# A change to a kernel

A Trainium2 kernel in raw Bass. Each change is traced through the code before it is run; then its result is given, and at the end why.

## The inputs

From the reference program:

~~~python
D_MODEL = 1024
BATCH = 1
SEQ = 512
DEPTH = 1
ROPE_THETA = 500000.0
NORM_EPS = 1e-6
BLOCK_Q = 128
MLA_HEADS = 8
MLA_NOPE_DIM = 64
MLA_ROPE_DIM = 32
MLA_QK_DIM = MLA_NOPE_DIM + MLA_ROPE_DIM
MLA_V_DIM = 64
MLA_Q_RANK = 384
MLA_KV_RANK = 256
MLA_WIDTH = MLA_HEADS * MLA_V_DIM
DIFF_HEADS = 4
DIFF_HEAD_DIM = 64
DIFF_V_DIM = 2 * DIFF_HEAD_DIM
DIFF_ROT_DIM = DIFF_HEAD_DIM // 4
DIFF_QK_WIDTH = DIFF_HEADS * 2 * DIFF_HEAD_DIM
DIFF_WIDTH = DIFF_HEADS * DIFF_V_DIM
N_BRANCHES = 2
IN_SIZES = (MLA_Q_RANK, MLA_KV_RANK, MLA_ROPE_DIM, DIFF_QK_WIDTH, DIFF_QK_WIDTH, DIFF_WIDTH, N_BRANCHES * D_MODEL)
IN_WIDTH = MLA_Q_RANK + MLA_KV_RANK + MLA_ROPE_DIM + 2 * DIFF_QK_WIDTH + DIFF_WIDTH + N_BRANCHES * D_MODEL
FFN_HIDDEN = ((-(-8 * D_MODEL // 3) + 255) // 256) * 256
CHUNK = 64
EPS = 1e-6
ATT_HEADS = 16
ATT_KV_HEADS = 2
HEAD_DIM = 64
ATT_GROUP = ATT_HEADS // ATT_KV_HEADS
ATT_WIDTH = ATT_HEADS * HEAD_DIM
KV_WIDTH = ATT_KV_HEADS * HEAD_DIM
def setup_inputs(seed=0):
    out = dict(first_inputs(seed))
    for name, value in second_inputs(seed + 1).items():
        if name != "x":
            out[name + "_2"] = value
    return out
def setup_inputs(seed=0):
    import zlib
    import numpy as np
    out = dict(_drawn_inputs(seed))
    spreads = {}
    factors = {'norm_mix_g': 3.063,
     'b_gate': 3.195,
     'mla_q_norm_g': 8.0,
     'mla_kv_norm_g': 8.0,
     'diff_lambda_k1': 8.0,
     'diff_lambda_q2': 8.0,
     'diff_subln_g': 6.647,
     'norm_ffn_g': 3.972,
     'norm_final_g': 2.842,
     'norm_g_2': 3.021,
     'b_merge_2': 24.562,
     'att_sinks_2': 64.0,
     'sg_b_2': 2.905,
     'sg_ln_g_2': 8.0,
     'sg_ln_b_2': 29.666}
    for name, (base, spread) in spreads.items():
        noise = np.random.default_rng([zlib.crc32(name.encode()), seed]).standard_normal(out[name].shape)
        drawn = base * np.exp(spread * noise) if base else spread * noise
        out[name] = __import__('jax').numpy.asarray(drawn.astype(out[name].dtype))
    for name, factor in factors.items():
        out[name] = (out[name] * factor).astype(out[name].dtype)
    return out
~~~

## The kernel

This version passes the check below. Parts that the changes do not touch are left out, as marked.

~~~python
import math
from contextlib import ExitStack
import concourse.bass as bass
from concourse import mybir
ALU = mybir.AluOpType
ACT = mybir.ActivationFunctionType
AX = mybir.AxisListType
F32 = mybir.dt.float32
F32R = mybir.dt.float32r
I32 = mybir.dt.int32
P = 128
S = 512
TT = S // P
D = 1024
KD = D // P
# ... lines 16 to 18 left out
MH, MN, MR, MV = 8, 64, 32, 64
MQ = MN + MR
QR, KVR = 384, 256
LAT = QR + KVR + MR
DH, DD, DV = 4, 64, 128
# ... lines 24 to 26 left out
AH, AG, AD = 16, 2, 64
# ... lines 28 to 30 left out
ROW0 = {}
# ... lines 32 to 39 stand in the diff
_u = 0
for _n, _c in COUNTS:
    U0[_n] = _u
# ... lines 43 to 48 left out
for _n, _c in COUNTS:
    for _i in range(_c):
# ... lines 51 to 57 left out
        elif _at == _per - 1:
            for _b in range(4):
                FULL[_g + _b // 2, _b % 2] = ("first", _first + _b + 1) if _b < 3 else ("used", len(GROUP))
            _first, _g = _first + 3, _g + 2
def group_of(u):
# ... lines 63 to 93 stand in the diff
    return 2 * (g - sum(a < g for a in ACT_FREED)) + m + 1
# ... lines 95 to 101 left out
def build(nc, A):
    with ExitStack() as ctx:
        def sem(name):
            return ctx.enter_context(nc.semaphore(name))
        def sems(names):
            return [sem(n) for n in names.split()]
        def keep(name, shape, dt=F32):
            return ctx.enter_context(nc.sbuf_tensor(name, shape, dt))
        def overlay(*tensors):
            with ExitStack() as sub:
                return [sub.enter_context(nc.sbuf_tensor(n, s, d)) for n, s, d in tensors]
# ... lines 113 to 123 left out
        assert NROWS <= 64
# ... lines 125 to 156 stand in the diff
        with ExitStack() as b2:
            def b2keep(name, shape, dt=F32):
                return b2.enter_context(nc.sbuf_tensor(name, shape, dt))
            def b2share(*tensors):
                with ExitStack() as sub:
                    return [sub.enter_context(nc.sbuf_tensor(n, s, d)) for n, s, d in tensors]
# ... lines 163 to 177 left out
        ps_s = ctx.enter_context(nc.psum_tensor("ps_s", [P, 2, S], F32))
        ps_t = ctx.enter_context(nc.psum_tensor("ps_t", [P, S], F32))
# ... lines 180 to 200 left out
        first_bank_full, bank_free, bank_free_act = sems("first_bank_full bank_free bank_free_act")
# ... lines 202 to 208 left out
        dve_chain, act_chain, pool_chain = sems("dve_chain act_chain pool_chain")
        (norm_squared, rstd_made, norm_scaled, norm_scaled_act, norm_turned, norm_hi, norm_lo) = sems(
            "norm_squared rstd_made norm_scaled norm_scaled_act norm_turned norm_hi norm_lo")
        angle_ready, sincos_made, lam_summed, lam_exp = sems("angle_ready sincos_made lam_summed lam_exp")
# ... lines 213 to 218 stand in the diff
         diff_rinv_made) = sems(
            "diff_s_full diff_max_made diff_exp_made diff_p_ready diff_t_full diff_pt_made diff_pv_done "
            "diff_rinv_made")
        (o_copied, o_squared, diff_rstd_made, o_scaled, o_turned, od_hi_made, od_made) = sems(
            "o_copied o_squared diff_rstd_made o_scaled o_turned od_hi_made od_made")
        merged, merged_hi, merged_lo, h_hi_made, h_lo_made = sems("merged merged_hi merged_lo h_hi_made h_lo_made")
# ... lines 225 to 241 left out
        wbm, wbd, wout = chunks(A["w_branch_mla"]), chunks(A["w_branch_diff"]), chunks(A["w_out"])
# ... lines 243 to 246 left out
        def unit_source(u):
# ... lines 248 to 260 left out
            if name in ("out", "wo"):
# ... lines 262 to 268 stand in the diff
            if name == "qn":
# ... lines 270 to 274 left out
            if name == "mv":
                return ukv[:, :, :, MN:MN + MV], 2, 512
# ... lines 277 to 284 stand in the diff
                m = {"att": wao, "sgo": wso}[name]
                return m[:, :, c0:c0 + w], 8, w
# ... lines 287 to 291 left out
        def _(sp):
# ... lines 293 to 300 left out
            def straight(u):
                if u >= 2:
                    sp.wait_ge(w_lo_made, u - 1)
                load(u, u % 2, *unit_source(u))
# ... lines 305 to 356 left out
                sp.dma_start(ov[:, t, :], res[:, t, :]).then_inc(out_written, 16)
# ... lines 358 to 364 stand in the diff
            pool.memset(ident[:, :], 1.0).then_inc(pool_chain, 1)
            pool.memset(tmp[:, 0, 0:P], 0.0).then_inc(pool_chain, 1)
            pool.memset(tmp[:, 1, :], 0.0).then_inc(pool_chain, 1)
# ... lines 368 to 380 left out
            G = nc.gpsimd
            linked = [4]
            def linked_after(ins):
# ... lines 384 to 389 stand in the diff
                linked_after(G.tensor_scalar(v, diff_ssq, 1.0 / DV, EPS, ALU.mult, ALU.add))
                if hd:
                    pool.wait_ge(o_scaled, TT * hd)
# ... lines 393 to 404 left out
        def _(act):
            def hi(u):
                s = u % 2
                src, k, w = unit_source(u)
                act.wait_ge(w_landed[s], landed_count(u))
                if u >= 2:
                    act.wait_ge(w_used, u - 1)
                nc.scalar.activation(w_hi[:, s, 0:k * w], stage[:, s, 0:k * w], ACT.Copy).then_inc(w_hi_made, 1)
            def bank(u, b):
                g, m = group_of(u) + b // 2, b % 2
                by, count = FULL[g, m]
                if by == "first":
                    act.wait_ge(first_bank_full, count)
                else:
                    act.wait_ge(w_used, count)
                return ps_mm[:, 2 * (g % 2) + m, :]
            def hi_half(u, h):
                s = u % 2
                src, k, w = unit_source(u)
                act.wait_ge(w_landed[s], landed_count(u))
                if u >= 2:
                    act.wait_ge(w_used, u - 1)
                n = k * w // 2
                ins = nc.scalar.activation(w_hi[:, s, h * n:(h + 1) * n], stage[:, s, h * n:(h + 1) * n], ACT.Copy)
                if h:
                    ins.then_inc(w_hi_made, 1)
            def squares(src, out, acc, signal):
                nc.scalar.activation(out, src, ACT.Square, accum_out=acc).then_inc(signal, 1)
            def norm_hi_chunk(row, base, k):
                act.wait_ge(norm_turned, base + k + 1)
                nc.scalar.activation(act_hi[:, k, :], side_bank(k), ACT.Copy,
                                     scale=col[:, ROW0[row] + k:ROW0[row] + k + 1]).then_inc(norm_hi, 1)
            def norm_hi_chunks(row, base):
# ... lines 438 to 445 stand in the diff
                                         ).then_inc(signal, 1)
# ... lines 447 to 479 left out
            act.wait_ge(bank_free, freed(2, 1))
            for t in range(TT):
                squares(lat[:, t, 0:QR], tmp[:, 0, 0:QR], ssq[:, t:t + 1], lat_squared)
# ... lines 483 to 510 stand in the diff
                    dst, i, scale = (qm, v - U0["qn"], MQ ** -0.5) if v < U0["qp"] else (km, v - U0["kn"], 1.0)
                    for m in range(2):
                        nc.scalar.activation(dst[0:MN, 4 * i + 2 * m + 1, :], bank(v, m)[MN:P, :],
                                             ACT.Copy, scale=scale).then_inc(nope_kept, 1)
                if v == U0["kn"] + 1 or v == U0["mv"]:
# ... lines 516 to 523 stand in the diff
                    nc.scalar.activation(om_hi[rr, h // 2, :], ps_o[rr, :], ACT.Copy).then_inc(o_hi_made, 1)
                if LAG <= p < NP + LAG:
# ... lines 526 to 540 left out
                                         accum_out=rsum[:, p % 4:p % 4 + 1]).then_inc(exp_made, 1)
# ... lines 542 to 554 stand in the diff
                if 0 <= hd < DH and r == 0:
                    act.wait_ge(diff_pv_done, 4 * hd + 4)
                    act.wait_ge(diff_rinv_made, hd + 1)
                    if hd:
                        act.wait_ge(o_turned, hd)
                    for t in range(TT):
                        c = 4 * (hd % 2) + t
                        nc.scalar.activation(o_sb[:, t * P:(t + 1) * P], ps_o[:, t * P:(t + 1) * P], ACT.Copy,
# ... lines 563 to 569 stand in the diff
                    q = p - LAG
# ... lines 571 to 587 left out
                if 0 <= hd < DH and r == 0:
# ... lines 589 to 596 stand in the diff
                if c >= 0:
                    act.wait_ge(merged, c + 1)
                    nc.scalar.activation(act_hi[:, c, :], gates[:, c, :], ACT.Copy, scale=0.5).then_inc(merged_hi, 1)
# ... lines 600 to 663 left out
            def z_bank(u, m):
                if u > U0["zs"]:
                    act.wait_ge(bank_free, freed(u - 1, m))
                nc.scalar.activation(tmp[:, m, :], bank(u, m), ACT.Tanh, scale=0.5
                                     ).then_inc(z_tanh, 1)
# ... lines 669 to 679 left out
            for p in range(WIN_STEPS + 1):
# ... lines 681 to 702 left out
                                             ).then_inc(win_exp_made, 1)
# ... lines 704 to 714 stand in the diff
                for m in range(2):
                    c = 2 * i + m
                    act.wait_ge(bank_free, freed(u - 1, m))
# ... lines 718 to 773 left out
        def _(dve):
# ... lines 775 to 782 left out
            def lo(u):
                s = u % 2
                src, k, w = unit_source(u)
                dve.wait_ge(w_hi_made, u + 1)
                V.tensor_tensor(w_lo[:, s, 0:k * w], stage[:, s, 0:k * w], w_hi[:, s, 0:k * w].bitcast(F32),
                                ALU.subtract).then_inc(w_lo_made, 1)
            def lo_half(u, h):
                s = u % 2
                src, k, w = unit_source(u)
                dve.wait_ge(w_hi_made, u + 1)
                n = k * w // 2
                ins = V.tensor_tensor(w_lo[:, s, h * n:(h + 1) * n], stage[:, s, h * n:(h + 1) * n],
                                      w_hi[:, s, h * n:(h + 1) * n].bitcast(F32), ALU.subtract)
                if h:
                    ins.then_inc(w_lo_made, 1)
            def bank(u, b):
                g, m = group_of(u) + b // 2, b % 2
                by, count = FULL[g, m]
                if by == "first":
                    dve.wait_ge(first_bank_full, count)
                else:
                    dve.wait_ge(w_used, count)
                return ps_mm[:, 2 * (g % 2) + m, :]
            def rsqrt_of(n, made=None, c0=0):
# ... lines 807 to 809 left out
                for step in range(3):
                    after(link(V.tensor_tensor(t, y, y, ALU.mult)))
                    after(link(V.scalar_tensor_tensor(out=t, in0=t, scalar=-0.5, in1=v, op0=ALU.mult, op1=ALU.mult)))
                    ins = V.scalar_tensor_tensor(out=y, in0=t, scalar=1.5, in1=y, op0=ALU.add, op1=ALU.mult)
# ... lines 814 to 863 left out
            for k in range(KD):
                dve.wait_ge(norm_hi, k + 1)
                if k < 4:
                    cc = slice(512 * k, 512 * k + 512)
                    ins = V.tensor_tensor(w_lo[:, 0, cc], stage[:, 0, cc], w_hi[:, 0, cc].bitcast(F32), ALU.subtract)
# ... lines 869 to 923 left out
            for t in range(TT):
                V.tensor_scalar(lat[:, t, 0:QR], lat[:, t, 0:QR], rstd[:, t:t + 1], None, ALU.mult
# ... lines 926 to 932 stand in the diff
                V.scalar_tensor_tensor(out=lt_lo[:, i, :], in0=side_bank(i), scalar=col[:, row:row + 1],
                                       in1=lt_hi[:, i, :].bitcast(F32), op0=ALU.mult, op1=ALU.subtract
# ... lines 935 to 941 stand in the diff
            t = tmp[rr, 1, :]
            after(link(V.stream_shuffle(t, src, swap16)))
            after(link(V.tensor_tensor(t, t, rope_m[rr, 1, :], ALU.mult)))
            after(link(V.tensor_tensor(tmp[rr, 0, :], src, rope_m[rr, 0, :], ALU.mult)))
# ... lines 946 to 952 stand in the diff
                t = tmp[:, m, :]
                c0 = link(V.stream_shuffle(t, src, swap))
                V.scalar_tensor_tensor(out=dst, in0=src, scalar=scale, in1=tab[:, 0, :], op0=ALU.mult, op1=ALU.mult
                                       ).then_inc(bank_free, 1)
                after(c0)
                after(link(V.scalar_tensor_tensor(out=t, in0=t, scalar=scale, in1=tab[:, 1, :], op0=ALU.mult,
                                                  op1=ALU.mult)))
                dve.wait_ge(bank_free, freed(u, m))
                if signal is not None:
                    V.tensor_tensor(dst, dst, t, ALU.add).then_inc(signal, 1)
                    dve.wait_ge(signal, count)
                else:
                    after(link(V.tensor_tensor(dst, dst, t, ALU.add)))
            for u in range(U0["qn"], U0["mv"]):
                if u != U0["kn"]:
                    lo(u + 1)
                for m in range(2):
# ... lines 970 to 975 left out
                    if u < U0["qp"]:
                        i = u - U0["qn"]
                        dve.wait_ge(nope_kept, 2 * i + m + 1)
                        V.tensor_scalar(qm[0:MN, 4 * i + 2 * m, :], src[0:MN, :], MQ ** -0.5, None, ALU.mult
                                        ).then_inc(bank_free, 1)
                    else:
                        i = u - U0["kn"]
                        dve.wait_ge(nope_kept, 4 + 2 * i + m + 1)
# ... lines 984 to 989 stand in the diff
                    n = P * (p % 4 + 1)
                    b = p % 4
                    dve.wait_ge(s_full, p + 1)
# ... lines 993 to 1002 left out
                if 1 <= p <= NP:
# ... lines 1004 to 1008 left out
# ... lines 1009 to 1040 stand in the diff
                    for e in range(2):
# ... lines 1042 to 1061 left out
                if 0 <= hd < DH and r == 2:
                    dve.wait_ge(diff_rstd_made, hd + 1)
# ... lines 1064 to 1079 stand in the diff
                                           ).then_inc(merged_lo, 1)
# ... lines 1081 to 1159 left out
            def z_bank(u, m, c, n):
                dve.wait_ge(z_tanh, n + 1)
                V.scalar_tensor_tensor(out=gu[:, c, :], in0=tmp[:, m, :], scalar=1.0, in1=bank(u, m), op0=ALU.add,
                                       op1=ALU.mult).then_inc(bank_free, 1)
# ... lines 1164 to 1188 left out
            for p in range(WIN_STEPS + 2):
# ... lines 1190 to 1221 left out
                if p >= LAG + 1 and (p - LAG - 1) % 4 == 3 and p - LAG - 1 < NP:
                    g8 = (p - LAG - 1) // 4
                    dve.wait_ge(win_pv_done, 4 * g8 + 4)
# ... lines 1225 to 1235 stand in the diff
                for m in range(2):
# ... lines 1237 to 1319 left out
        def _(pe):
# ... lines 1321 to 1392 left out
            acts_x = (act_hi, act_lo)
            def straight(u, kind, acts, a=0, b=None, chunk_waits=None, w_by_chunk=False):
                src, k, w = unit_source(u)
                g = group_of(u)
# ... lines 1397 to 1408 stand in the diff
                             start=True, stop=True)
# ... lines 1410 to 1430 left out
            turn_chunks(x_sc, 1, 0)
# ... lines 1432 to 1439 stand in the diff
                    pe.wait_ge(lat_lo, i - 3)
                for t in range(TT):
                    if i < 5:
                        ins = T.transpose(side_bank(i)[:, t * P:(t + 1) * P], lat[:, t, i * P:(i + 1) * P], ident[:, :])
# ... lines 1444 to 1451 stand in the diff
            for i in range(3):
                straight(U0["qn"] + i, "F", lat_q)
# ... lines 1454 to 1459 left out
            for p in range(MLA_STEPS):
# ... lines 1461 to 1472 left out
                if q >= 0:
# ... lines 1474 to 1476 left out
                        pe.wait_ge(pt_made, q)
# ... lines 1478 to 1484 stand in the diff
                        pe.wait_ge(bank_free, freed(U0["mv"], 3))
# ... lines 1486 to 1488 left out
                    rr = slice((h % 2) * MV, (h % 2) * MV + MV)
                    for j in range(t + 1):
# ... lines 1491 to 1500 stand in the diff
            NP = 4 * DH
            for p in range(DIFF_STEPS):
                if p < NP:
                    h, t = p // 4, p % 4
                    n = P * (t + 1)
# ... lines 1506 to 1513 stand in the diff
                if 0 <= q < NP:
# ... lines 1515 to 1518 left out
                    if q >= 7 and (q - 7) % 4 == 0:
                        pe.wait_ge(od_made, (q - 7) // 4 + 1)
# ... lines 1521 to 1527 stand in the diff
                    if t == 0 and h:
# ... lines 1529 to 1533 left out
                if q >= 6 and (q - 6) % 4 == 0:
                    hd = (q - 6) // 4
                    pe.wait_ge(o_scaled, 4 * hd + 4)
                    pe.wait_ge(diff_pt_made, min(q + 1, NP))
                    for t in range(TT):
# ... lines 1539 to 1545 stand in the diff
            turn_chunks(n_sc, 2, KD)
            uf = U0["ffn"]
            gf = group_of(uf)
            for h in range(2):
                unit(uf + h, (uf + h) % 2, (gf + h) % 2, lambda m: bank_due(gf + h, m), "F", 8, 256, acts_x,
                     chunk_waits=(norm_lo, KD) if h == 0 else None)
# ... lines 1552 to 1585 left out
            for p in range(WIN_STEPS):
# ... lines 1587 to 1605 left out
                if 0 <= q < NP:
# ... lines 1607 to 1613 left out
                    for e in range(2):
                        for kb in range(0 if q // 8 else 1, 2):
# ... lines 1616 to 1622 stand in the diff
                    pe.wait_ge(win_pt_made, min(q + 1, NP))
# ... lines 1624 to 1697 left out
~~~

## The check

Each version is built for the chip and then run in the instruction-level simulator with its race detector on. The run must end, and the outputs must be finite and agree with the reference within bounds. A version can fail by a data race, a semaphore race, a deadlock, NaN or inf, wrong values, a read of memory that it has not written, or a refusal by the build. The simulator fills memory that was never written with NaN and refuses most reads of bytes that still belong to an earlier tile.

## Change 1, to the kernel above

~~~diff
--- before.py
+++ after.py
@@ -32,8 +32,8 @@
 for _n, _c in ROWS:
     ROW0[_n] = sum(c for _, c in ROWS[:len(ROW0)])
 NROWS = sum(c for _, c in ROWS)
-COUNTS = [("lat", 3), ("gate_a", 4), ("qn", 2), ("qp", 1), ("kn", 2), ("mv", 1), ("gate_b", 4), ("dq", 2), ("dk", 2),
-          ("dv", 2), ("mrg_m", 4), ("mrg_d", 4), ("out", 4), ("ffn", 22), ("down", 12),
+COUNTS = [("lat", 3), ("dv", 2), ("qn", 2), ("qp", 1), ("kn", 2), ("mv", 1), ("dk", 2), ("dq", 2),
+          ("gate_m", 8), ("gate_b", 4), ("mrg_d", 4), ("out", 4), ("ffn", 22), ("down", 12),
           ("q2", 4), ("kv2", 1), ("za", 4), ("zs", 4), ("u2", 4), ("vs", 4), ("ga", 4), ("att", 4), ("gs", 4),
           ("sgo", 4), ("wo", 4)]
 U0 = {}
@@ -63,31 +63,39 @@
     return GROUP[u]
 def window_head(i, e):
     return 4 * (i // 2) + i % 2 + 2 * e
-ACT_FREED = ([group_of(U0[n]) + i for n in ("gate_a", "gate_b") for i in range(4)]
+ACT_FREED = ([group_of(U0[n]) + i for n in ("dk", "dq") for i in range(2)]
+             + [group_of(U0["gate_m"]) + 2 * i for i in range(4)]
+             + [group_of(U0["gate_b"]) + i for i in range(4)]
              + [group_of(U0["ffn"]) + 2 * j for j in range(KF // 2)]
              + [group_of(U0[n]) + i for n in ("za", "ga", "gs") for i in range(4)])
 LAG = 3
 class Stream:
-    def __init__(self, name, units, per, weights):
-        self.name, self.per = name, per
-        self.cuts = [units * per * sum(weights[:p]) // sum(weights) for p in range(len(weights) + 1)]
+    def __init__(self, first, per, weights):
+        self.first, self.per = first, per
+        total, begins = sum(per), [sum(per[:i]) for i in range(len(per))]
+        self.cuts = [total * sum(weights[:p]) // sum(weights) for p in range(len(weights) + 1)]
         def step_of(n):
             return next(p for p in range(len(weights)) if self.cuts[p + 1] > n)
+        self.begins = begins
         self.banks = {}
         self.starts = {}
-        for i in range(units):
-            self.starts[step_of(i * per)] = U0[name] + i
+        for i, (n0, n) in enumerate(zip(begins, per)):
+            self.starts.setdefault(step_of(n0), []).append(first + i)
             for m in range(2):
-                self.banks.setdefault(step_of(i * per + (m + 1) * per // 2 - 1) + 1, []).append((i, m))
+                self.banks.setdefault(step_of(n0 + (m + 1) * n // 2 - 1) + 1, []).append((first + i, m))
     def started(self, p):
-        return self.starts.get(p)
+        return self.starts.get(p, ())
+    def pieces(self, p):
+        a, b = self.cuts[p], self.cuts[p + 1]
+        return [(self.first + i, max(a, n0) - n0, min(b, n0 + n) - n0)
+                for i, (n0, n) in enumerate(zip(self.begins, self.per)) if a < b and n0 < b and a < n0 + n]
 MLA_STEPS = 4 * MH + LAG
-MLA_STREAM = Stream("gate_b", 4, 48, [0, 0, 1] + [2] * (MLA_STEPS - 3))
+MLA_STREAM = Stream(U0["dk"], [48] * 4, [0, 0, 1] + [2] * (MLA_STEPS - 3))
 DIFF_STEPS = 4 * DH + LAG + 4
-DIFF_STREAM = Stream("mrg_m", 4, 24, [2] * 4 * DH + [3] * LAG + [4, 4, 4, 0])
+DIFF_STREAM = Stream(U0["gate_m"] + 1, [24, 48, 24, 48, 24, 48, 24], [2] * 4 * DH + [3] * LAG + [4, 4, 4, 0])
 WIN_PIECES = 32
 WIN_STEPS = WIN_PIECES + LAG + 2
-WIN_STREAM = Stream("zs", 4, 48, [1] * WIN_STEPS)
+WIN_STREAM = Stream(U0["zs"], [48] * 4, [1] * WIN_STEPS)
 def act_freed(g, m):
     return 2 * sum(a < g for a in ACT_FREED) + m + 1
 def dve_freed(g, m):
@@ -125,32 +133,24 @@
         small = keep("small", [P, 384])
         rope2 = keep("rope2", [P, 2, S])
         tmp = keep("tmp", [P, 2, S])
-        (rope_m, rope_d, pt) = overlay(("rope_m", [P, 2, S], F32), ("rope_d", [P, 2, S], F32), ("pt", [P, 2, S], F32))
+        (rope_m, rope_d, pt, dq) = overlay(("rope_m", [P, 2, S], F32), ("rope_d", [P, 2, S], F32), ("pt", [P, 2, S], F32),
+                                           ("dq", [P, 2, S], F32))
         (p2, o_sb, o_sq) = overlay(("p2", [P, 2, S], F32), ("o_sb", [P, S], F32), ("o_sq", [P, S], F32))
         res = keep("res", [P, TT, D])
         (x_in, x_sc, rows, lamv, pos_i, pos_i2, pos_f, rt) = overlay(
             ("x_in", [P, TT, D], F32), ("x_sc", [P, TT, D], F32), ("rows", [P, P], F32), ("lamv", [P, 4, DD], F32),
             ("pos_i", [P, S], I32), ("pos_i2", [P, S], I32), ("pos_f", [P, 2, S], F32), ("rt", [P, 4, S], F32))
-        with ExitStack() as b1:
-            def b1keep(name, shape, dt=F32):
-                return b1.enter_context(nc.sbuf_tensor(name, shape, dt))
-            gates = b1keep("gates", [P, 16, S])
-            with ExitStack() as sub:
-                lt_hi = sub.enter_context(nc.sbuf_tensor("lt_hi", [P, 5, S], F32R))
-                lt_lo = sub.enter_context(nc.sbuf_tensor("lt_lo", [P, 5, S], F32R))
-            om_hi = b1keep("om_hi", [P, 4, S], F32R)
-            om_lo = b1keep("om_lo", [P, 4, S], F32R)
-            prob = b1keep("prob", [P, 4, S])
-            with ExitStack() as sub:
-                qm, km, vm = [sub.enter_context(nc.sbuf_tensor(n, s, F32)) for n, s in (
-                    ("qm", [P, MH, S]), ("km", [P, MH, S]), ("vm", [P, TT, MH * MV]))]
-            with ExitStack() as sub:
-                sub.enter_context(nc.sbuf_tensor("pad_lat", [P, MH, S], F32))
-                lat = sub.enter_context(nc.sbuf_tensor("lat", [P, TT, LAT], F32))
-            with ExitStack() as sub:
-                dq, dk, dv = [sub.enter_context(nc.sbuf_tensor(n, [P, TT, S], F32)) for n in ("dq", "dk", "dv")]
-                od_hi = sub.enter_context(nc.sbuf_tensor("od_hi", [P, DH, S], F32R))
-                od_lo = sub.enter_context(nc.sbuf_tensor("od_lo", [P, DH, S], F32R))
+        (qm, km, vm, dk, dv, om_hi, om_lo, prob, qd) = overlay(
+            ("qm", [P, MH, S], F32), ("km", [P, MH, S], F32), ("vm", [P, TT, MH * MV], F32), ("dk", [P, DH, S], F32),
+            ("dv", [P, TT, S], F32), ("om_hi", [P, 4, S], F32R), ("om_lo", [P, 4, S], F32R), ("prob", [P, 4, S], F32),
+            ("qd", [P, 2 * DH, S], F32R))
+        (kd_hi, kd_lo, gates, _, od) = overlay(
+            ("kd_hi", [P, 2 * DH, S], F32R), ("kd_lo", [P, 2 * DH, S], F32R), ("gates", [P, 8, S], F32),
+            ("pad_od", [P, 16, S], F32), ("od", [P, DH, 2, S], F32R))
+        (gates_b,) = overlay(("gates_b", [P, 8, S], F32))
+        (_, lt_hi, lt_lo, _, lat) = overlay(
+            ("pad_lt", [P, 28, S], F32), ("lt_hi", [P, 5, S], F32R), ("lt_lo", [P, 5, S], F32R),
+            ("pad_lat", [P, 2, S], F32), ("lat", [P, TT, LAT], F32))
         (h_hi, h_lo, sl, gf_b) = overlay(("h_hi", [P, KF, S], F32R), ("h_lo", [P, KF, S], F32R),
                                          ("sl", [P, 2, S], F32), ("gf_b", [P, D], F32))
         (n_sc,) = overlay(("n_sc", [P, TT, D], F32))
@@ -213,6 +213,8 @@
         (lat_squared, lat_scaled, lat_turned, lat_hi, lat_lo, kpe_spread) = sems(
             "lat_squared lat_scaled lat_turned lat_hi lat_lo kpe_spread")
         nope_kept, qp_roped, q_spread = sems("nope_kept qp_roped q_spread")
+        d_swapped, d_roped, qd_hi_made, qd_lo_made, kd_hi_made, kd_lo_made = sems(
+            "d_swapped d_roped qd_hi_made qd_lo_made kd_hi_made kd_lo_made")
         (s_full, max_made, exp_made, p_ready, t_full, pt_made, pv_done, o_hi_made, o_free) = sems(
             "s_full max_made exp_made p_ready t_full pt_made pv_done o_hi_made o_free")
         (diff_s_full, diff_max_made, diff_exp_made, diff_p_ready, diff_t_full, diff_pt_made, diff_pv_done,
@@ -262,7 +264,10 @@
                 return wide({"out": wout, "wo": wo2}[name], 512 * (i // 2), i % 2)
             if name == "down":
                 return wide(w_down, 512 * (i // 6), i % 6, DOWN_K)
-            if name == "gate_a":
+            if name == "gate_m":
+                c0 = 256 * (i // 2)
+                if i % 2:
+                    return wbm[:, :, c0:c0 + w], 4, w
                 return w_in[:, :, C_G + c0:C_G + c0 + w], 8, w
             if name == "gate_b":
                 return w_in[:, :, C_G + 1024 + c0:C_G + 1024 + c0 + w], 8, w
@@ -277,8 +282,6 @@
             if name in ("dq", "dk"):
                 b = {"dq": C_DQ, "dk": C_DK}[name]
                 return w_in[:, :, b + c0:b + c0 + w], 8, w
-            if name == "mrg_m":
-                return wbm[:, :, c0:c0 + w], 4, w
             if name == "mrg_d":
                 return wbd[:, :, c0:c0 + w], 4, w
             if name in ("att", "sgo"):
@@ -358,7 +361,7 @@
             sp.wait_ge(out_written, 16 * TT)
         def landed_count(u):
             def dmas(v):
-                return 3 if U0["qn"] <= v < U0["kn"] else 2 if U0["kn"] <= v < U0["gate_b"] else 1
+                return 3 if U0["qn"] <= v < U0["kn"] else 2 if U0["kn"] <= v < U0["dk"] else 1
             return 16 * sum(dmas(v) for v in range(u % 2, u + 1, 2))
         @block.gpsimd
         def _(pool):
@@ -384,6 +387,14 @@
                 linked[0] += 1
                 ins.then_inc(pool_chain, 1)
                 pool.wait_ge(pool_chain, linked[0])
+            for n in range(2 * DH):
+                dst = dk[:, n, :] if n < DH else dq[:, n % 2, :]
+                t = tmp[:, n % 2, :]
+                pool.wait_ge(d_swapped, n + 1)
+                pool.wait_ge(sincos_made, 2)
+                linked_after(G.tensor_tensor(dst, dst, rope_d[:, 0, :], ALU.mult))
+                linked_after(G.tensor_tensor(t, t, rope_d[:, 1, :], ALU.mult))
+                G.tensor_tensor(dst, dst, t, ALU.add).then_inc(d_roped, 1)
             v, y, t = diff_var, diff_rstd, diff_nt
             for hd in range(DH):
                 pool.wait_ge(o_squared, TT * (hd + 1))
@@ -438,8 +449,29 @@
                 for k in range(KD):
                     norm_hi_chunk(row, base, k)
             def gate_bank(u, m, c):
-                nc.scalar.activation(gates[:, c, :], bank(u, m), ACT.Tanh, scale=0.5,
+                nc.scalar.activation((gates, gates_b)[c // 8][:, c % 8, :], bank(u, m), ACT.Tanh, scale=0.5,
                                      bias=hcol[:, ROW0["b_gate"] + c:ROW0["b_gate"] + c + 1]).then_inc(bank_free_act, 1)
+            def diff_bank(u, m):
+                n = 2 * (u - U0["dk"]) + m
+                if n < DH:
+                    nc.scalar.activation(dk[:, n, :], bank(u, m), ACT.Copy).then_inc(bank_free_act, 1)
+                else:
+                    if n >= DH + 2:
+                        act.wait_ge(qd_lo_made, 2 * (n - DH - 1))
+                    nc.scalar.activation(dq[:, n % 2, :], bank(u, m), ACT.Copy, scale=DD ** -0.5
+                                         ).then_inc(bank_free_act, 1)
+            def diff_q_hi(hd):
+                act.wait_ge(d_roped, DH + hd + 1)
+                for e in range(2):
+                    rr = slice(e * DD, e * DD + DD)
+                    nc.scalar.activation(qd[rr, 2 * hd + e, :], dq[rr, hd % 2, :], ACT.Copy).then_inc(qd_hi_made, 1)
+            def diff_k_hi(hd):
+                act.wait_ge(d_roped, hd + 1)
+                act.wait_ge(s_full, 4 * MH)
+                for e in range(2):
+                    for half in range(2):
+                        nc.scalar.activation(kd_hi[half * DD:half * DD + DD, 2 * hd + e, :], dk[e * DD:e * DD + DD, hd, :],
+                                             ACT.Copy).then_inc(kd_hi_made, 1)
             def scale_tiles(out, src, c0=0, signal=norm_scaled_act):
                 for t, n in ((1, D), (3, D // 2)):
                     nc.scalar.activation(out[:, t, 0:n], src[:, t, 0:n], ACT.Copy, scale=rstd[:, c0 + t:c0 + t + 1]
@@ -483,28 +515,18 @@
                 act.wait_ge(lat_squared, 2 * t + 1)
                 squares(lat[:, t, QR:QR + KVR], tmp[:, 0, 0:KVR], ssq[:, 4 + t:5 + t], lat_squared)
                 act.wait_ge(lat_squared, 2 * t + 2)
-            for m in range(2):
-                gate_bank(3, m, m)
             hi(5)
-            for m in range(2):
-                gate_bank(4, m, 2 + m)
             for i in range(5):
                 row = ROW0["mla_q_norm_g"] + i
                 act.wait_ge(lat_turned, i + 1)
                 nc.scalar.activation(lt_hi[:, i, :], side_bank(i), ACT.Copy, scale=col[:, row:row + 1]
                                      ).then_inc(lat_hi, 1)
-            hi(6)
-            for m in range(2):
-                gate_bank(5, m, 4 + m)
-            hi(7)
-            for m in range(2):
-                gate_bank(6, m, 6 + m)
             def spread_q(h):
                 if h % 4 == 0:
                     act.wait_ge(qp_roped, h // 4 + 1)
                 nc.scalar.activation(qm[MN:MQ, h, :], prob[32 * (h % 4):32 * (h % 4) + 32, 2 + h // 4, :],
                                      ACT.Copy).then_inc(q_spread, 1)
-            for u in range(U0["qn"] + 1, U0["gate_b"] + 1):
+            for u in range(U0["qn"] + 1, U0["dk"] + 1):
                 hi(u)
                 v = u - 1
                 if v < U0["qp"] or U0["kn"] <= v < U0["mv"]:
@@ -516,8 +538,8 @@
                     for h in range(2 * (v - U0["kn"]) - 2, 2 * (v - U0["kn"])):
                         spread_q(h)
             NP = 4 * MH
-            for p in range(MLA_STEPS + 1):
-                if p > LAG and (p - LAG - 1) % 4 == 3:
+            for p in range(MLA_STEPS + 3):
+                if p > LAG and (p - LAG - 1) % 4 == 3 and p - LAG - 1 < NP:
                     h = (p - LAG - 1) // 4
                     rr = slice((h % 2) * MV, (h % 2) * MV + MV)
                     act.wait_ge(pv_done, p - LAG)
@@ -542,13 +564,20 @@
                 if p < 2:
                     spread_q(4 + 2 * p)
                     spread_q(5 + 2 * p)
-                for i, m in MLA_STREAM.banks.get(p, ()):
-                    gate_bank(U0["gate_b"] + i, m, 8 + 2 * i + m)
+                for u, m in MLA_STREAM.banks.get(p, ()):
+                    diff_bank(u, m)
+                for u, m in MLA_STREAM.banks.get(p - 2, ()):
+                    if u >= U0["dq"]:
+                        diff_q_hi(2 * (u - U0["dq"]) + m)
+                if NP < p <= NP + DH:
+                    diff_k_hi(p - NP - 1)
                 for h in range(2):
-                    if MLA_STREAM.started(p - 1 - h) is not None:
-                        hi_half(MLA_STREAM.started(p - 1 - h) + 1, h)
-            for u in range(U0["dq"] + 1, U0["mrg_m"] + 1):
-                hi(u)
+                    for u in MLA_STREAM.started(p - 1 - h):
+                        hi_half(u + 1, h)
+                if p == MLA_STEPS + 1:
+                    hi(U0["gate_m"] + 1)
+            for m in range(2):
+                gate_bank(U0["gate_m"], m, m)
             NP = 4 * DH
             for p in range(DIFF_STEPS + 1):
                 hd, r = (p - LAG - 4) // 4, (p - LAG - 4) % 4
@@ -563,7 +592,7 @@
                                              scale=diff_rinv[:, c:c + 1]).then_inc(o_copied, 1)
                 if 0 <= hd < DH and r == 3:
                     act.wait_ge(o_turned, hd + 1)
-                    nc.scalar.activation(od_hi[:, hd, :], ps_t[:, :], ACT.Copy,
+                    nc.scalar.activation(od[:, hd, 0, :], ps_t[:, :], ACT.Copy,
                                          scale=col[:, ROW0["diff_subln_g"]:ROW0["diff_subln_g"] + 1]
                                          ).then_inc(od_hi_made, 1)
                 if LAG <= p < NP + LAG:
@@ -589,8 +618,18 @@
                     for t in range(TT):
                         act.wait_ge(o_copied, 4 * hd + t + 1)
                         squares(o_sb[:, t * P:(t + 1) * P], o_sq[:, t * P:(t + 1) * P], diff_ssq[:, t:t + 1], o_squared)
-                if DIFF_STREAM.started(p - 1) is not None:
-                    hi(DIFF_STREAM.started(p - 1) + 1)
+                for u, m in DIFF_STREAM.banks.get(p, ()):
+                    i = u - U0["gate_m"]
+                    if i % 2 == 0:
+                        if i == 4 and m == 0:
+                            act.wait_ge(kd_lo_made, 4 * DH)
+                        gate_bank(u, m, i + m)
+                for u in DIFF_STREAM.started(p):
+                    hi(u + 1)
+            for i in range(4):
+                hi(U0["gate_b"] + i + 1)
+                for m in range(2):
+                    gate_bank(U0["gate_b"] + i, m, 8 + 2 * i + m)
             for c in range(-1, 8):
                 if c % 2 and c < 7:
                     hi(U0["mrg_d"] + (c + 1) // 2 + 1)
@@ -704,11 +743,11 @@
                 if p >= 1 and (p - 1) % 4 == 3 and p - 1 < NP:
                     act.wait_ge(sink_diff, (p - 1) // 4 + 1)
                     nc.scalar.activation(esink, dsink, ACT.Exp).then_inc(sink_exp, 1)
-                for i, m in WIN_STREAM.banks.get(p, ()):
-                    z_bank(U0["zs"] + i, m)
+                for u, m in WIN_STREAM.banks.get(p, ()):
+                    z_bank(u, m)
                 for h in range(2):
-                    if WIN_STREAM.started(p - 1 - h) is not None:
-                        hi_half(WIN_STREAM.started(p - 1 - h) + 1, h)
+                    for u in WIN_STREAM.started(p - 1 - h):
+                        hi_half(u + 1, h)
             for i in range(4):
                 u = U0["u2"] + i
                 hi(u + 1)
@@ -926,7 +965,7 @@
                                 ).then_inc(lat_scaled, 1)
                 V.tensor_scalar(lat[:, t, QR:QR + KVR], lat[:, t, QR:QR + KVR], rstd[:, 4 + t:5 + t], None, ALU.mult
                                 ).then_inc(lat_scaled, 1)
-            lo(5)
+            lo(U0["qn"])
             for i in range(5):
                 row = ROW0["mla_q_norm_g"] + i
                 dve.wait_ge(lat_hi, i + 1)
@@ -935,7 +974,6 @@
                                        ).then_inc(lat_lo, 1)
             swap16 = [i ^ 16 for i in range(32)]
             swap8 = [i ^ 8 if i < 16 else i for i in range(32)]
-            lo(6)
             dve.wait_ge(lat_turned, 6)
             rr = slice(MN, MQ)
             src = side_bank(5)[MN:MQ, :]
@@ -946,7 +984,9 @@
             after(link(V.tensor_tensor(tmp[rr, 0, :], tmp[rr, 0, :], t, ALU.add)))
             for h in range(MH):
                 V.tensor_copy(km[MN:MQ, h, :], tmp[rr, 0, :]).then_inc(kpe_spread, 1)
-            lo(7)
+            dve.wait_ge(sincos_made, 3)
+            for t in range(TT):
+                V.tensor_copy(dv[:, t, :], bank(U0["dv"] + 1, t)).then_inc(bank_free, 1)
             dve.wait_ge(kpe_spread, MH)
             def rope_bank(u, m, dst, tab, swap, scale=1.0, signal=None, count=None):
                 src = bank(u, m)
@@ -984,6 +1024,19 @@
                         V.tensor_copy(km[0:MN, 4 * i + 2 * m, :], src[0:MN, :]).then_inc(bank_free, 1)
             for t in range(TT):
                 V.tensor_copy(vm[:, t, :], bank(U0["mv"], t)).then_inc(bank_free, 1)
+            def diff_q_lo(hd):
+                for e in range(2):
+                    rr, other = slice(e * DD, e * DD + DD), slice((1 - e) * DD, (1 - e) * DD + DD)
+                    dve.wait_ge(qd_hi_made, 2 * hd + e + 1)
+                    V.tensor_tensor(qd[other, 2 * hd + e, :], dq[rr, hd % 2, :], qd[rr, 2 * hd + e, :].bitcast(F32),
+                                    ALU.subtract).then_inc(qd_lo_made, 1)
+            def diff_k_lo(hd):
+                for e in range(2):
+                    rr = slice(e * DD, e * DD + DD)
+                    for half in range(2):
+                        dve.wait_ge(kd_hi_made, 4 * hd + 2 * e + 2)
+                        V.tensor_tensor(kd_lo[half * DD:half * DD + DD, 2 * hd + e, :], dk[rr, hd, :],
+                                        kd_hi[rr, 2 * hd + e, :].bitcast(F32), ALU.subtract).then_inc(kd_lo_made, 1)
             NP = 4 * MH
             for p in range(MLA_STEPS + 3):
                 if p < NP:
@@ -1009,32 +1062,37 @@
                     V.tensor_scalar(prob[:, b, 0:n], prob[:, b, 0:n], rinv[:, b:b + 1], None, ALU.mult
                                     ).then_inc(p_ready, 1)
                 if p < 2:
-                    lo_half(U0["gate_b"], p)
+                    lo_half(U0["dk"], p)
+                for u, m in MLA_STREAM.banks.get(p, ()):
+                    n = 2 * (u - U0["dk"]) + m
+                    dve.wait_ge(bank_free_act, act_freed(group_of(u), m))
+                    if n >= 2:
+                        dve.wait_ge(d_roped, n - 1)
+                    V.stream_shuffle(tmp[:, n % 2, :], dk[:, n, :] if n < DH else dq[:, n % 2, :], swap8
+                                     ).then_inc(d_swapped, 1)
+                for u, m in MLA_STREAM.banks.get(p - 2, ()):
+                    if u >= U0["dq"]:
+                        diff_q_lo(2 * (u - U0["dq"]) + m)
+                if NP < p <= NP + DH:
+                    diff_k_lo(p - NP - 1)
                 for h in range(2):
-                    if MLA_STREAM.started(p - 3 - h) is not None:
-                        lo_half(MLA_STREAM.started(p - 3 - h) + 1, h)
-            for name, dst in (("dq", dq), ("dk", dk)):
-                for i in range(2):
-                    u = U0[name] + i
-                    lo(u + 1)
-                    for m in range(2):
-                        rope_bank(u, m, dst[:, 2 * i + m, :], rope_d, swap8, DD ** -0.5 if name == "dq" else 1.0)
-            for i in range(2):
-                u = U0["dv"] + i
-                lo(u + 1)
-                for t in range(TT if i else 0):
-                    V.tensor_copy(dv[:, t, :], bank(u, t)).then_inc(bank_free, 1)
-            def gated(u, m, c):
-                V.scalar_tensor_tensor(out=gates[:, c, :], in0=gates[:, c, :], scalar=1.0, in1=bank(u, m),
+                    for u in MLA_STREAM.started(p - 3 - h):
+                        lo_half(u + 1, h)
+                if p == MLA_STEPS + 1:
+                    lo(U0["gate_m"] + 1)
+            def gated(u, m, c, gate_unit):
+                dve.wait_ge(bank_free_act, act_freed(group_of(gate_unit), m))
+                g = (gates, gates_b)[c // 8][:, c % 8, :]
+                V.scalar_tensor_tensor(out=g, in0=g, scalar=1.0, in1=bank(u, m),
                                        op0=ALU.add, op1=ALU.mult).then_inc(bank_free, 1)
             NP = 4 * DH
             for p in range(DIFF_STEPS + 1):
                 hd, r = (p - LAG - 4) // 4, (p - LAG - 4) % 4
                 if 0 <= hd < DH and r == 3:
                     dve.wait_ge(od_hi_made, hd + 1)
-                    V.scalar_tensor_tensor(out=od_lo[:, hd, :], in0=ps_t[:, :],
+                    V.scalar_tensor_tensor(out=od[:, hd, 1, :], in0=ps_t[:, :],
                                            scalar=col[:, ROW0["diff_subln_g"]:ROW0["diff_subln_g"] + 1],
-                                           in1=od_hi[:, hd, :].bitcast(F32), op0=ALU.mult, op1=ALU.subtract
+                                           in1=od[:, hd, 0, :].bitcast(F32), op0=ALU.mult, op1=ALU.subtract
                                            ).then_inc(od_made, 1)
                 if p < NP:
                     n = P * (p % 4 + 1)
@@ -1064,16 +1122,20 @@
                     for t in range(TT):
                         V.tensor_scalar(o_sb[:, t * P:t * P + P], o_sb[:, t * P:t * P + P], diff_rstd[:, t:t + 1], None,
                                         ALU.mult).then_inc(o_scaled, 1)
-                for i, m in DIFF_STREAM.banks.get(p, ()):
-                    gated(U0["mrg_m"] + i, m, 2 * i + m)
-                if DIFF_STREAM.started(p - 2) is not None:
-                    lo(DIFF_STREAM.started(p - 2) + 1)
+                for u, m in DIFF_STREAM.banks.get(p, ()):
+                    i = u - U0["gate_m"]
+                    if i % 2:
+                        gated(u, m, i - 1 + m, u - 1)
+                for u in DIFF_STREAM.started(p - 1):
+                    lo(u + 1)
+            for i in range(4):
+                lo(U0["gate_b"] + i + 1)
             for c in range(-1, 8):
                 if c >= 0:
                     u, m = U0["mrg_d"] + c // 2, c % 2
-                    gated(u, m, 8 + c)
+                    gated(u, m, 8 + c, U0["gate_b"] + c // 2)
                     dve.wait_ge(bank_free, freed(u, m))
-                    V.tensor_tensor(gates[:, c, :], gates[:, c, :], gates[:, 8 + c, :], ALU.add).then_inc(merged, 1)
+                    V.tensor_tensor(gates[:, c, :], gates[:, c, :], gates_b[:, c, :], ALU.add).then_inc(merged, 1)
                     dve.wait_ge(merged_hi, c + 1)
                     V.scalar_tensor_tensor(out=act_lo[:, c, :], in0=gates[:, c, :], scalar=0.5,
                                            in1=act_hi[:, c, :].bitcast(F32), op0=ALU.mult, op1=ALU.subtract
@@ -1225,11 +1287,12 @@
                     V.tensor_tensor(a_tok[:, g8 % 2, :].rearrange("p (h n) -> p h n", h=8),
                                     ps_o[:, :].rearrange("p (h n) -> p h n", h=8),
                                     rden2.unsqueeze(2).broadcast_to([P, 8, AD]), ALU.mult).then_inc(a_kept, 1)
-                for i, m in WIN_STREAM.banks.get(p, ()):
-                    z_bank(U0["zs"] + i, m, 2 * i + m, 2 * i + m)
+                for u, m in WIN_STREAM.banks.get(p, ()):
+                    n = 2 * (u - U0["zs"]) + m
+                    z_bank(u, m, n, n)
                 for h in range(2):
-                    if WIN_STREAM.started(p - 3 - h) is not None:
-                        lo_half(WIN_STREAM.started(p - 3 - h) + 1, h)
+                    for u in WIN_STREAM.started(p - 3 - h):
+                        lo_half(u + 1, h)
             for i in range(4):
                 u = U0["u2"] + i
                 lo(u + 1)
@@ -1397,12 +1460,8 @@
                 unit(u, u % 2, g % 2, lambda m: bank_due(g, m), kind, k, w, acts, a, b,
                      chunk_waits=chunk_waits, w_by_chunk=w_by_chunk)
             def stream(st, p, acts):
-                a, b = st.cuts[p], st.cuts[p + 1]
-                while a < b:
-                    i = a // st.per
-                    e = min(b, (i + 1) * st.per)
-                    straight(U0[st.name] + i, "F", acts, a - i * st.per, e - i * st.per)
-                    a = e
+                for u, a, b in st.pieces(p):
+                    straight(u, "F", acts(u), a, b)
             def keep_warm(n):
                 for _ in range(n):
                     T.matmul(ps_o[:, :], ident_r[:, :], window_r[:, :, :].rearrange("p e n -> p (e n)"),
@@ -1432,8 +1491,7 @@
             wide_unit(0, acts_x, chunk_waits=(norm_lo, 0), w_by_chunk=True)
             wide_unit(1, acts_x, chunk_waits=(norm_lo, 0))
             straight(2, "T", acts_x)
-            straight(3, "F", acts_x)
-            straight(4, "F", acts_x)
+            wide_unit(U0["dv"], acts_x)
             pe.wait_ge(lat_scaled, 2 * TT)
             for i in range(6):
                 if i >= 4:
@@ -1444,8 +1502,7 @@
                     else:
                         ins = T.transpose(side_bank(i)[0:MQ, t * P:(t + 1) * P], lat[:, t, LAT - MQ:LAT], ident[:, :])
                 ins.then_inc(lat_turned, 1)
-            straight(5, "F", acts_x)
-            straight(6, "F", acts_x)
+            wide_unit(U0["dv"] + 1, acts_x)
             lat_q = (lt_hi[:, 0:3, :], lt_lo[:, 0:3, :])
             lat_kv = (lt_hi[:, 3:5, :], lt_lo[:, 3:5, :])
             pe.wait_ge(lat_lo, 5)
@@ -1478,7 +1535,7 @@
                     for j in range(t + 1):
                         ins = T.transpose(ps_t[:, j * P:(j + 1) * P], prob[:, q % 4, j * P:(j + 1) * P], ident[:, :])
                     ins.then_inc(t_full, 1)
-                stream(MLA_STREAM, p, acts_x)
+                stream(MLA_STREAM, p, lambda u: acts_x)
                 if q >= 0:
                     h, t = q // 4, q % 4
                     if q == 0:
@@ -1491,10 +1548,7 @@
                         ins = T.matmul(ps_o[rr, t * P:(t + 1) * P], vm[:, j, h * MV:(h + 1) * MV],
                                        pt[:, q % 2, j * P:(j + 1) * P], start=(j == 0), stop=(j == t))
                     ins.then_inc(pv_done, 1)
-            for i in range(4):
-                straight(U0["dq"] + i, "F", acts_x)
-            for i in range(2):
-                wide_unit(U0["dv"] + i, acts_x)
+            straight(U0["gate_m"], "F", acts_x)
             pe.wait_ge(bank_free, freed(U0["dv"] + 1, 3))
             pe.wait_ge(o_free, MH)
             om = (om_hi, om_lo)
@@ -1506,8 +1560,12 @@
                     for e in range(2):
                         if p >= 1:
                             pe.wait_ge(diff_exp_made, 2 * (p - 1) + e + 1)
-                        rr = slice(e * DD, e * DD + DD)
-                        T.matmul(ps_s[:, e, 0:n], dq[rr, h, t * P:(t + 1) * P], dk[rr, h, 0:n], start=True, stop=False)
+                        if t == 0 and e == 0:
+                            pe.wait_ge(qd_lo_made, 2 * h + 2)
+                            pe.wait_ge(kd_lo_made, 4 * h + 4)
+                        for k in (kd_hi, kd_lo):
+                            T.matmul(ps_s[:, e, 0:n], qd[:, 2 * h + e, t * P:(t + 1) * P], k[:, 2 * h + e, 0:n],
+                                     start=(k is kd_hi), stop=False)
                         T.matmul(ps_s[:, e, n - P:n], ident_r[:, :], causal_r[:, :], start=False, stop=True
                                  ).then_inc(diff_s_full, 1)
                 q = p - LAG
@@ -1521,7 +1579,7 @@
                     for j in range(t + 1):
                         ins = T.transpose(ps_t[:, j * P:(j + 1) * P], prob[:, q % 4, j * P:(j + 1) * P], ident[:, :])
                     ins.then_inc(diff_t_full, 1)
-                stream(DIFF_STREAM, p, om)
+                stream(DIFF_STREAM, p, lambda u: om if (u - U0["gate_m"]) % 2 else acts_x)
                 if 0 <= q < NP:
                     h, t = q // 4, q % 4
                     pe.wait_ge(diff_pt_made, q + 1)
@@ -1539,7 +1597,10 @@
                         ins = T.transpose(ps_t[:, t * P:(t + 1) * P], o_sb[:, t * P:(t + 1) * P], ident[:, :])
                     ins.then_inc(o_turned, 1)
             for i in range(4):
-                straight(U0["mrg_d"] + i, "F", (od_hi, od_lo), chunk_waits=(od_made, 0) if i == 0 else None)
+                straight(U0["gate_b"] + i, "F", acts_x)
+            pe.wait_ge(od_made, DH)
+            for i in range(4):
+                straight(U0["mrg_d"] + i, "F", (od[:, :, 0, :], od[:, :, 1, :]))
             for i in range(4):
                 wide_unit(U0["out"] + i, acts_x, chunk_waits=(merged_lo, 0) if i < 2 else None)
             keep_warm(6)
@@ -1616,7 +1677,7 @@
                             c = (2 * e + kb) * P
                             ins = T.transpose(ps_t[:, c:c + P], prob2[:, q % 4, c:c + P], ident[:, :])
                     ins.then_inc(win_t_full, 1)
-                stream(WIN_STREAM, p, acts_x)
+                stream(WIN_STREAM, p, lambda u: acts_x)
                 if q >= 4 and q % 4 == 0:
                     g8 = (q - 4) // 4
                     pe.wait_ge(a_kept, g8 + 1)
~~~

### Trace

1. The hunks in order.
   - COUNTS: dv follows lat, then qn, qp, kn, mv, dk, dq, gate_m (8), gate_b, mrg_d.
   - ACT_FREED and Stream: uneven unit sizes, lists of starts.
   - SBUF overlays: dq joins rope_m/rope_d/pt; qd, kd_hi, kd_lo, od, gates_b, lt and lat are placed anew.
   - Six semaphores: d_swapped, d_roped, qd/kd hi/lo.
   - unit_source and landed_count.
   - Pool: rotary for eight tiles.
   - ACT: diff_bank, diff_q_hi, diff_k_hi, gate banks, longer MLA loop.
   - DVE: dv copies, shuffles, lo halves, gated with an ACT wait.
   - PE: wide dv units, float32r scores, new streams, mrg_d from od.

2. Layout. `overlay` closes its stack, so each call starts again at the same base. In KiB from the rope base: rope_m 0-4, rope_d 4-8, pt 8-12, dq 12-16; the following `res` keeps 0-16, so dq costs no space. From the x_in base: qm 0-16, km 16-32, vm 32-40, dk 40-48, dv 48-56, om_hi 56-64, om_lo 64-72, prob 72-80, qd 80-96. Over them: kd_hi 0-16, kd_lo 16-32, gates 32-48, od 80-96, gates_b 0-16, lt_hi 56-66, lt_lo 66-76, lat 80-90.5. The older inputs are x_in 0-16, x_sc 16-32 and rt 41.5-49.5. The top stays at 96, as h_hi and h_lo already need.

3. Does dv overwrite rt in 48-49.5? DVE copies dv after the lt_lo loop (`dve.wait_ge(lat_hi, i + 1)`) and after `sincos_made` 3. The sincos producers are left out. The old lt_lo lay at 42-52, over the same rt, behind the same lat_hi wait, and that ordering point still precedes the copy.

4. Does lt_lo collide with prob? It covers prob slots 0 and 1. The rotated q uses slots 2 and 3 (`prob[..., 2 + h // 4, :]`). Slot 0 gets softmax data only after s_full 1, which PE raises after the mv matmuls; matmuls complete in program order by the Trainium skill's TensorE page. Closed. om_hi comes later still, after pv_done.

5. kd over qm/km: ACT waits `s_full, 4 * MH` = 32, so every MLA score is finished. DVE writes kd_lo only after kd_hi_made, so it inherits that wait. For head 0, e=0 it waits 2 (both halves); head 3, e=1 waits 16. Heads run at p=33..36.

6. The rotary ring. Bank n is copied by ACT; DVE waits act_freed, shuffles to tmp[n%2]; Pool waits d_swapped n+1 and sincos_made 2, multiplies both with chained waits, and adds with d_roped. For n=2 DVE waits d_roped 1, for n=7 it waits 6: tile n-2 is finished. dq slots: n=6 waits qd_lo_made 2 and n=7 waits 4, which are both halves of heads 0 and 1. The shuffle sees already scaled q, which commutes. Pool touches SBUF only.

7. MLA steps. Cuts are 192*(2p-5)/65 at index p. Bank ends 23, 47, 71, 95, 119, 143, 167, 191 give bank steps 7, 11, 15, 19, 23, 27, 31, 35. q_hi and q_lo follow at 25, 29, 33, 37. Both loops now run to 37, so head 3 is covered. At p=31 ACT needs q_lo(0), which DVE issued at 25: no cycle. At p=37 `p - LAG - 1 < NP` holds back the om copy; its last is p=35, h=7.

8. Score arithmetic: qd holds q_hi on rows rr and q_lo on the other 64; kd_hi and kd_lo hold k parts on both halves. Two matmuls give all four products. The mask matmul closes the group with start only on kd_hi. DVE inputs dq[rr] and qd[rr] share a start quadrant, so the two-input hang rule of the Trainium skill's VectorE page is not met; likewise for dk[rr], kd_hi[rr]. PE waits qd_lo 2h+2 and kd_lo 4h+4 at t=0, e=0, covering both components.

9. Weight units. lat 0-2, dv 3-4, qn 5-6, qp 7, kn 8-9, mv 10, dk 11-12, dq 13-14, gate_m 15-22, gate_b 23-26. ACT: hi(5), then hi(6..11), halves give 12-15, p=36 gives 16. DVE: lo(5), the loop, lo_half(11), then the stream and lo(16) at 36; lo(9) is in left-out lines. hi(16) needs w_used 15, the end of dq, at PE step 34. Counts 3 for qn/qp and 2 for kn/mv agree with their new range. Units before ffn remain 35, so slot parity holds.

10. Diff stream: 240 pieces over weight 53. Starts for units 16..22 are at steps 0, 2, 8, 10, 16, 17, 20. The tight place is 16 then 17: unit 21 starts on PE at step 17; ACT issues hi(21) at step 16, DVE lo(21) at step 17. Does DVE's step 17 need PE's stream of step 17? Its gated banks there come from step 16, and o_scaled for head 2 rests on ACT's step 15. No cycle in the printed lines. Last banks of unit 22 fall at 22, inside the range to 23. hi(23) comes from started(20).

11. Gates. Are they written over live bytes? c=0..3 lie on vm: the gate_m matmuls follow all PV on PE. c=4..7 lie on dk: ACT waits kd_lo_made 16 at i==4. Could that be late? It is raised in the MLA loop, so it always arrives. gates_b lies on kd_hi; ACT's bank wait follows PE's last score. ACT frees are counted in group order: dk, dq, gate_m even units, gate_b, which is the order ACT issues them; DVE's odd units keep theirs.

12. od over qd: od[hd] covers qd 2hd and 2hd+1 exactly. ACT writes after o_turned hd+1, which PE raises after the scores of head hd. DVE's half waits od_hi_made. PE waits od_made 4 before mrg_d. The merge reads gates after `bank_free` and gates_b after its ACT wait.

13. o_sb on rope_d: ACT writes it after passing d_roped 8 in the MLA loop. dq in res[:, 3]: the line filling res is left out, so that one stays unproven; pt and o_sb already bind the same tensor until the diff phase ends.

14. No printed line yields a fault. The riskiest new access is gates c=4..7 over dk, closed by `act.wait_ge(kd_lo_made, 4 * DH)`; next is kd_hi over qm, closed by `act.wait_ge(s_full, 4 * MH)`. A residual risk of a race sits in the unseen res load and the unseen group lines. The forecast is a pass.

Verdict before the run: it passes the check (chance of passing: 77 in 100).

### Result

The version passed the check. It also gave the right result on a Trainium2 chip.

## Why change 1 passed

A near version deadlocked:

~~~text
DeadlockException: Deadlock detected!
simulate(): machine quiescent with 8 timeline(s) still parked — deadlock:
  Core 0: DVE waits for ACT, ACT waits for PE, PE waits for DVE.
  The program has branches, so an instruction said to be still to come may never run.
  Core 0: DVE is stuck at I-2852 (TensorScalarPtr, kernel.py:1093): od_hi_made (Sem180) is 2 and must be >= 3. ACT I-1121 (Activation, kernel.py:595) would add 1, but ACT is stuck at it; 1 more instruction would add to it.
[cut]
~~~

From that version to this one (the hunks that bear on the fault; 5 others are left out):

~~~diff
--- before.py
+++ after.py
@@ -625,6 +625,6 @@
                             act.wait_ge(kd_lo_made, 4 * DH)
                         gate_bank(u, m, i + m)
-                if DIFF_STREAM.started(p - 1) is not None:
-                    hi(DIFF_STREAM.started(p - 1) + 1)
+                for u in DIFF_STREAM.started(p):
+                    hi(u + 1)
             for i in range(4):
                 hi(U0["gate_b"] + i + 1)
@@ -1127,6 +1127,6 @@
                     if i % 2:
                         gated(u, m, i - 1 + m, u - 1)
-                if DIFF_STREAM.started(p - 2) is not None:
-                    lo(DIFF_STREAM.started(p - 2) + 1)
+                for u in DIFF_STREAM.started(p - 1):
+                    lo(u + 1)
             for i in range(4):
                 lo(U0["gate_b"] + i + 1)
~~~

The place most likely to break is the diff stream's weight hand-off. Its starts for units 16 to 22 are steps 0, 2, 8, 10, 16, 17, 20, so unit 21 starts one step after unit 20. `for u in DIFF_STREAM.started(p): hi(u + 1)` issues hi(21) in ACT's step 16. `for u in DIFF_STREAM.started(p - 1): lo(u + 1)` issues lo(21) in DVE's step 17. Neither waits on anything PE does from its step-17 stream onward: unit 20's first bank was filled in step 16, and head 2's squares were made in ACT's step 15.

The near version used `started(p - 2)` on DVE, which puts lo(21) in step 18. DVE's step 18 begins with `dve.wait_ge(od_hi_made, hd + 1)`, hd=2, the message's "is 2 and must be >= 3". ACT must first pass `act.wait_ge(o_turned, hd + 1)`. PE raises o_turned for head 2 at q=14, also step 17, but behind `stream`, which needs lo(21). That is the printed ring DVE, ACT, PE. The message does not name PE's instruction; that it is unit 21's stream follows from the code.

The deciding rule is from the code: each queue issues in program order, so a half unit must be issued before any wait that depends on PE work behind its use. The list form of `starts` changes nothing here, since no two starts share a step. The version also ran correctly on the chip.

The trace in hindsight. The forecast was right. Step 10 decided it: it named 16 then 17 as the tight place and found the new issue steps 16 and 17. It did not follow o_turned, which sits behind the stream in PE's step 17.
Step 2 is false: "as h_hi and h_lo already need". Those two end at 88 KiB; sl and gf_b bring the top to 96.
Step 7 is false: "At p=37 `p - LAG - 1 < NP` holds back the om copy". There 33 % 4 is 1, so the `== 3` test already fails; the next hit would be p=39, outside the loop.
Steps 3 and 13 (rt readers, the res load), lo(9) in step 9 and the group lines rested on left-out code. The pass shows no race reported there.

To carry over. When a streamed schedule gets units of unequal length, list the start steps, take the closest pair, and check that each engine's preparation of the later unit is issued before any wait that needs PE work placed behind that unit's first matmul.
